# A change to a kernel

A Trainium2 kernel in raw Bass. Each change is traced through the code before it is run; then its result is given, and at the end why.

## The inputs

From the reference program:

~~~python
D_MODEL = 1024
BATCH = 1
SEQ = 256
DEPTH = 2
MIX_WIDTH = D_MODEL
HALF_W = MIX_WIDTH // 2
HEAD_DIM = 64
A_HEADS = HALF_W // (2 * HEAD_DIM)
A_QK_W = A_HEADS * 2 * HEAD_DIM
A_V_W = A_HEADS * 2 * HEAD_DIM
B_HEADS = HALF_W // HEAD_DIM
B_W = B_HEADS * HEAD_DIM
IDX_HEADS = 8
IDX_DIM = 32
DSA_TOPK = 256
C_HEADS = HALF_W // HEAD_DIM
C_W = C_HEADS * HEAD_DIM
MOBA_BLOCK = 256
MOBA_TOPK = 3
S5_GROUP_CH = 16
S5_GROUPS = HALF_W // S5_GROUP_CH
S5_STATE = 64
S5_W = S5_GROUPS * S5_GROUP_CH
ROPE_THETA = 500000.0
ROT_HEAD = HEAD_DIM // 4
ROT_IDX = IDX_DIM // 4
Q_BLOCK = 128
MOBA_QBLOCK = 64
N_GROUPS = 4
EXPERTS_PER_GROUP = 8
N_EXPERTS = N_GROUPS * EXPERTS_PER_GROUP
TOPK_FINE = 2
EXPERT_FF = 512
MOE_BLOCK = 128
NORM_EPS = 1e-6
N_EVEN = (DEPTH + 1) // 2
N_ODD = DEPTH // 2
EVEN_SPLIT = (A_QK_W, A_QK_W, A_V_W, B_W, B_W, B_W, IDX_HEADS * IDX_DIM, IDX_DIM, IDX_HEADS)
EVEN_IN = sum(EVEN_SPLIT)
ODD_SPLIT = (C_W, C_W, C_W, S5_W)
ODD_IN = sum(ODD_SPLIT)
~~~

The reference program's inputs, by name, type and shape:

~~~text
x: float32 [1, 256, 1024]
c: float32 [1, 1024]
ada_w: float32 [2, 1024, 6144]
ada_b: float32 [2, 6144]
moe_wg: float32 [2, 1024, 4]
moe_bg: float32 [2, 4]
moe_we: float32 [2, 1024, 32]
moe_be: float32 [2, 32]
moe_w1: float32 [2, 32, 1024, 512]
moe_w3: float32 [2, 32, 1024, 512]
moe_w2: float32 [2, 32, 512, 1024]
ev_w_in: float32 [1, 1024, 3368]
ev_w_out: float32 [1, 1024, 1024]
a_qn: float32 [1, 64]
a_kn: float32 [1, 64]
a_lq1: float32 [1, 64]
a_lk1: float32 [1, 64]
a_lq2: float32 [1, 64]
a_lk2: float32 [1, 64]
a_subln: float32 [1, 128]
b_qn: float32 [1, 64]
b_kn: float32 [1, 64]
b_idx_kn: float32 [1, 32]
od_w_in: float32 [1, 1024, 2048]
od_w_out: float32 [1, 1024, 1024]
c_qn: float32 [1, 64]
c_kn: float32 [1, 64]
s5_lam_re: float32 [1, 32, 64]
s5_lam_im: float32 [1, 32, 64]
s5_b_re: float32 [1, 32, 64, 16]
s5_b_im: float32 [1, 32, 64, 16]
s5_c_re: float32 [1, 32, 16, 64]
s5_c_im: float32 [1, 32, 16, 64]
s5_d: float32 [1, 32, 16]
s5_log_dt: float32 [1, 32]
s5_glu_w: float32 [1, 512, 512]
s5_glu_b: float32 [1, 512]
~~~

## The kernel

This version passes the check below. Parts that the changes do not touch are left out, as marked.

~~~python
from contextlib import ExitStack
import concourse.bass as bass
from concourse import mybir
F32 = mybir.dt.float32
I32 = mybir.dt.int32
ALU = mybir.AluOpType
ACT = mybir.ActivationFunctionType
AX = mybir.AxisListType.X
P = 128
D = 1024
KD = D // P
TOK = 256
TT = TOK // P
LAYERS = 2
NE, NG, EPG = 32, 4, 8
FF = 512
KF = FF // P
EPS = 1e-6
# ... lines 19 to 32 left out
ROOMS = RING + 2
# ... lines 34 to 52 left out
    slot, fill, old, last, count = [], [], [], {}, [0] * ROOMS
# ... lines 54 to 67 left out
        last[s] = n
# ... lines 69 to 71 left out
GE = 4
# ... lines 73 to 93 left out
def build(nc, a, cst_d, out_d):
    ctx = ExitStack()
    with ctx:
        def sb(name, shape, dt=F32):
            return ctx.enter_context(nc.sbuf_tensor(name, shape, dt))
        def sem(name):
            return ctx.enter_context(nc.semaphore(name))
        ring = sb("ring", [P, RING, SLOT])
        cst = sb("cst", [P, CONST_W])
        xT = sb("xT", [P, KD, TOK])
        hT = sb("hT", [P, KD, TOK])
        htok = sb("htok", [P, TT, D])
        brow = sb("brow", [48 * LAYERS, P])
        modb = sb("modb", [P, LAYERS, 48])
        modc = sb("modc", [P, LAYERS, 48])
# ... lines 109 to 117 left out
        wge = sb("wge", [P, LAYERS, KD, NG + NE])
        bge = sb("bge", [P, LAYERS, NG + NE])
        early = sb("early", [P, SLOT])
        BT = early[:, 0:2048].rearrange("p (a b c d) -> p a b c d", a=2, b=2, c=4)
        CT = early[:, 2048:3072].rearrange("p (a b c) -> p a b c", a=2, b=4)
        K0 = early[:, 3072:3200].rearrange("p (a b) -> p a b", a=4)
        modrow = early[:, 3200:3712]
# ... lines 125 to 129 left out
        rstd = sb("rstd", [P, TOK])
        small = sb("small", [P, 256])
        rankm = sb("rankm", [P, TT, PADE])
# ... lines 133 to 139 stand in the diff
        def C(name):
            lo, hi = CONST_AT[name]
            return cst[:, lo:hi]
        ident, ones, tri = C("ident"), C("ones"), C("tri")
# ... lines 144 to 160 left out
        Bd = s5_room[:, 0:2048].rearrange("p (v j c) -> p v j c", v=4, j=16)
        Cd = s5_room[:, 2048:3072].rearrange("p (v q s) -> p v q s", v=2, q=4)
# ... lines 163 to 196 left out
        sc_sb1 = uT.rearrange("p (a b) c -> p a b c", a=2)
# ... lines 198 to 203 stand in the diff
        Sd = work[:, KD * GE * CH:KD * GE * CH + TT * GE * CH].rearrange("p (t s) -> p t s", t=TT)
# ... lines 205 to 210 stand in the diff
        Sp = y2.rearrange("p (t s) -> p t s", t=TT)
# ... lines 212 to 221 left out
        ROUTER_PARAMS = []
# ... lines 223 to 236 left out
        A4 = ctx.enter_context(nc.psum_tensor("A4", [P, 4, 512], F32))
        B4, B5, B6, B7 = (ctx.enter_context(nc.psum_tensor(f"B{i}", [P, 512], F32)) for i in (4, 5, 6, 7))
        TRB = [B6, B7]
        OB = [B4, B5]
# ... lines 241 to 243 left out
        in_router = [sem(f"in_router{l}") for l in range(LAYERS)]
# ... lines 245 to 249 left out
        ada_done, ada_copied, oa_copied = sem("ada_rows_done"), sem("ada_rows_copied"), sem("a_outputs_copied")
        s5_slot = sem("s5_slot_free")
        sq_ready, ssq_done, var_ready, sd_ready, h_ready = (sem(n) for n in ("sq_ready", "ssq_done", "var_ready", "sd_ready", "h_ready"))
        proj_done, z_ready = sem("proj_done"), sem("z_ready")
        ms_ready, sq_root = sem("ms_ready"), sem("sq_root")
        tr_done, tr_ev = sem("tr_done"), sem("tr_evacuated")
        qk_ready = sem("qk_ready")
        idx_s, idx_relu, idx_acc_s = sem("idx_logits"), sem("idx_relu"), sem("idx_accumulated")
        score, score_read, negmax, expd, attn_ready = (sem(n) for n in ("score", "score_read", "negmax", "exp_done", "attn_ready"))
        pv_done, o_ready = sem("pv_done"), sem("o_ready")
        wout_done, x_upd = sem("wout_done"), sem("x_updated")
# ... lines 261 to 267 stand in the diff
                    return sem(name + tag)
# ... lines 269 to 281 left out
        main = MoeSems("")
        packed_map, packed, packed_dve, packed_act, start_ready, rows_ready = (sem(n) for n in (
            "packed_map_ready", "packed_dispatched", "packed_copied_dve", "packed_copied_act", "starts_ready", "expert_rows_ready"))
        more = [MoeSems(f"_more{l}") for l in range(LAYERS)]
        more_full = [[sem(f"more_full{l}_{m}") for m in range(3)] for l in range(LAYERS)]
        ranks_down = [sem(f"ranks_lowered{l}") for l in range(LAYERS)]
# ... lines 288 to 296 stand in the diff
        gelu_in, gelu_out, gy_ready, glu_done, sig_ready, yo_ready = (sem(n) for n in (
# ... lines 298 to 324 left out
        ORDER = ["x0", "x1", "x2", "x3", "bias", "ada0r0", "ada0c0", "lam", "idx0", "idx1", "ada0r1", "ada0c1",
                 "A0", "A1", "A2", "A3"] + [f"p{j}" for j in range(NA)] + ["ada0r2", "B0", "B1", "B2", "B3", "ada0c2"]
        for j in range(NA + LAG_PT):
            if 0 <= j - LAG_PT:
                ORDER.append(f"p{NA + j - LAG_PT}")
            if j == A_OUT_AT:
# ... lines 331 to 344 stand in the diff
        MORE = TOK // CH - 1
# ... lines 346 to 348 left out
        def more_chunks(eng, l, extra, body, before=None, after=None):
# ... lines 350 to 359 left out
        def _(sp):
            def slot_free(n):
                old = OLD_OF[n]
                if slot(n) == RING and old is None:
# ... lines 364 to 369 stand in the diff
                    if 0 <= old - N_MOE[l] < 3 * NE:
                        e, m = MOE_ORDER[old - N_MOE[l]]
                        sp.wait_ge(main.ab if m < 2 else main.y, NE * l + e + 1 + m // 2)
# ... lines 373 to 437 left out
        def _(pe):
# ... lines 439 to 448 left out
            def tr_unit(name, parts, waits=()):
                for s, v in waits:
                    pe.wait_ge(s, v)
                bank = pass_bank(name)
                for b, src in enumerate(parts):
                    n = src.shape[0]
                    ins = pe.transpose(bank[:, P * b:P * b + n], src, ident[0:n, 0:n])
                ins.then_inc(tr_done, 1)
# ... lines 457 to 484 left out
            def project0_part(i, part):
# ... lines 486 to 493 left out
                if part == 1:
                    ins.then_inc(proj_done, 1)
                    if t == 1:
                        pe.wait_ge(proj_done, g + 1)
                        pe.nop().then_inc(slot_used, 1)
            def sum_squares(q, b):
                pe.wait_ge(sq_ready, 4 * q + b + 1)
                for k in range(2 * b, 2 * b + 2):
                    ins = pe.matmul(B5[:, 0:TOK], ones, htok[:, :, :].rearrange("p t (a b) -> p (t a) b", b=TOK)[:, k, :],
# ... lines 503 to 508 stand in the diff
                for t in range(TT):
                    if done + t >= 2:
                        pe.wait_ge(z_ready, done + t - 1)
                    bank = OB[t]
# ... lines 513 to 518 left out
            def project1(m):
                ch, t = PROJ1[m]
                n, done = n_of(1, "in", 1 + ch), 18 + m
# ... lines 522 to 582 left out
            def out_proj(l, cc, b, first):
# ... lines 584 to 588 left out
                for k in range(4):
                    for f in (2 * b, 2 * b + 1):
                        ins = pe.matmul(A4[:, b, TOK * (f % 2):TOK * (f % 2) + TOK],
                                        slot4(n)[:, k, P * f:P * f + P], hT[:, 4 * cc + k, :],
                                        start=(first and k == 0 and f % 2 == 0), stop=(not first and k == 3),
# ... lines 594 to 629 stand in the diff
                pe.matmul(B5[:, NE:2 * NE], ones, M[0], start=True, stop=False)
# ... lines 631 to 641 stand in the diff
                        pe.wait_ge(packed_map, 2 * l + h + 1)
# ... lines 643 to 676 left out
                def down(sm, q, e1, w):
                    pe.wait_ge(sm.y_lo, e1 + 1)
                    pe.wait_ge(sm.y_hi, e1 + 1)
                    pe.wait_ge(sm.hidT, e1 + 1)
                    for k in range(KF):
                        for m in range(2):
# ... lines 683 to 701 stand in the diff
                    g = G % 2
                    if q < NE:
                        n1, n3 = n_moe(l, q, 0), n_moe(l, q, 1)
                        if q == 0:
                            pe.wait_ge(packed_dve, 4 * l + 2)
# ... lines 707 to 725 left out
                    if q < NE:
                        hidden_transposed(main, q, ebase + q)
# ... lines 728 to 734 stand in the diff
                    sm = more[l]
                    for part in range(NP5):
                        dispatch(sm, 0, part, gb + 1, gb * NP5 + part)
                    pe.wait_ge(sm.disp_ev, gb * NP5 + (NP5 + 1))
                    for j in range(GE):
                        e1 = gb * GE + j
# ... lines 741 to 764 left out
            def direct_term():
                bank = pass_bank("k0")
                pe.wait_ge(tr_ev, U["ct1"] + 1)
                for v in range(2):
                    for q4 in range(4):
                        for jj in range(4):
                            ins = pe.matmul(bank[32 * jj:32 * jj + 32, 32 * q4:32 * q4 + 32], Bd[:, v, 4 * q4 + jj, :],
# ... lines 772 to 784 stand in the diff
                    pe.wait_ge(idx_relu, 2)
# ... lines 786 to 843 left out
            for t in range(TT):
                tr_unit(f"oB{t}", [htok[:, t, 512 + P * b:512 + P * b + P] for b in range(4)], [(o_ready, 3 + t)])
# ... lines 846 to 857 stand in the diff
                    pe.wait_ge(bu_read, q4)
                for v in range(2):
                    for step in range(2):
                        for jj in range(4):
                            ins = pe.matmul(A4[:, jj, STEPS * v:STEPS * v + STEPS], BT[32 * jj:32 * jj + 32, 1 - step, v, q4, :],
                                            uT[32 * jj:32 * jj + 32, q4, step:TOK:2], start=(step == 0), stop=(step == 1),
                                            skip_group_check=True)
# ... lines 865 to 953 left out
        def _(dve):
            count = [0]
            def link(ins):
                count[0] += 1
                ins.then_inc(s_dve, 1)
                dve.wait_ge(s_dve, count[0])
            def tt(out, a0, a1, op):
                link(dve.tensor_tensor(out, a0, a1, op))
# ... lines 962 to 965 left out
            def tell(s, n=1):
                dve.nop().then_inc(s, n)
            roots = [0]
            def rsqrt(x):
                tell(ms_ready)
# ... lines 971 to 978 stand in the diff
                dve.wait_ge(tr_ev, U[done] + 1)
                tt(modc[:, l, lo:hi], modc[:, l, lo:hi], modb[:, l, lo:hi], ALU.add)
# ... lines 981 to 983 left out
            def norm_modulate(q):
# ... lines 985 to 993 stand in the diff
                if q == 0:
                    shift_and_scale(0)
                for h in range(2):
                    if q:
                        tt(hT[:, 4 * h:4 * h + 4, :], xT[:, 4 * h:4 * h + 4, :], rstd[:, :].unsqueeze(1).to_broadcast([P, 4, TOK]), ALU.mult)
                    for k in range(4 * h, 4 * h + 4):
                        ins = dve.tensor_scalar(hT[:, k, :], hT[:, k, :], modc[:, l, 24 * w + 8 + k:24 * w + 9 + k],
                                                modc[:, l, 24 * w + k:24 * w + k + 1], ALU.mult, ALU.add)
                    ins.then_inc(h_ready, 1)
# ... lines 1003 to 1076 left out
            def residual(l, w):
                add_bias(l, 24 * w + 16, 24 * w + 24, f"ada{l}c{1 + w}")
                for b in range(4):
# ... lines 1080 to 1083 left out
                    else:
                        dve.wait_ge(main.comb, (l + 1) * (NE // 2))
                    for f in (2 * b, 2 * b + 1):
                        ins = dve.scalar_tensor_tensor(xT[:, f, :], A4[:, b, TOK * (f % 2):TOK * (f % 2) + TOK],
                                                       modc[:, l, 24 * w + 16 + f:24 * w + 17 + f], xT[:, f, :], ALU.mult, ALU.add)
# ... lines 1089 to 1095 stand in the diff
                for t in range(TT):
                    ins = dve.scalar_tensor_tensor(Sp[:, t, TOK * h:TOK * h + TOK], C("time"), second[:, t, :],
                                                   Sp[:, t, TOK * h:TOK * h + TOK], ALU.is_equal, ALU.add)
                link(ins)
                tell(packed_map)
# ... lines 1101 to 1112 stand in the diff
                g4, e4 = sc[:, :, 8:12], sc[:, :, 12:16]
# ... lines 1114 to 1138 left out
                link(dve.tensor_tensor_scan(start, C("ones")[:, 0:NE], cnt, 0.0, ALU.mult, ALU.add))
# ... lines 1140 to 1144 left out
                stt(second, both, -1.0, first, ALU.add, ALU.subtract)
# ... lines 1146 to 1151 stand in the diff
                dve.tensor_reduce(s2[:, :, 0], dif, AX, ALU.add)
# ... lines 1153 to 1167 left out
            def advanced_outputs():
# ... lines 1169 to 1176 left out
                tt(tb, c_re, aim, ALU.mult)
# ... lines 1178 to 1187 stand in the diff
                        for j in range(GE):
# ... lines 1189 to 1192 left out
                def matrices(sm, col, made):
# ... lines 1194 to 1201 left out
                                                Sd[:, t, :].rearrange("p (e s) -> p e s", e=GE), w, ALU.mult)
# ... lines 1203 to 1210 stand in the diff
                                      silu_a[64:128, :].rearrange("p (q k) -> p q k", k=KF),
                                      B5[64:128, :].rearrange("p (q k) -> p q k", k=KF), ALU.mult).then_inc(sm.hid, 1)
                def copy_y(sm, q, e1):
                    dve.wait_ge(sm.y, e1 + 2)
# ... lines 1215 to 1222 stand in the diff
                combine_matrix(0)
# ... lines 1224 to 1240 left out
                def more_experts(gb, i):
# ... lines 1242 to 1245 left out
                    for j in range(GE):
                        e1 = gb * GE + j
# ... lines 1248 to 1258 left out
            for sm in (main, *more):
# ... lines 1260 to 1266 stand in the diff
            ts(ctmp[:, :], ctmp[:, :], 1.0, None, ALU.add)
# ... lines 1268 to 1401 left out
            out_rows(NA, 0, B5, NA + 4, 512)
# ... lines 1403 to 1409 stand in the diff
            norm_modulate(2)
            def s5_quad(q4):
                dve.wait_ge(bu_done, q4 + 1)
# ... lines 1413 to 1465 left out
            for j, (s, b, t) in enumerate(L1_UNITS):
                softmax_unit(16, j, s, b, t, sc_sb1, prob1)
                if j == 5:
                    dve.wait_ge(gy_ready, 1)
                    dve.wait_ge(sig_ready, 1)
                    dve.tensor_tensor(hT[:, 4:8, :], gy, vv[:, 1], ALU.mult).then_inc(yo_ready, 1)
# ... lines 1472 to 1478 stand in the diff
                dve.tensor_copy(htok[:, 0, 512 * h:512 * h + 512], (B4, B6)[h][:, :]).then_inc(x_ev, 1)
        @block.scalar
        def _(act):
            count = [0]
            def link(ins):
                count[0] += 1
                ins.then_inc(s_act, 1)
                act.wait_ge(s_act, count[0])
# ... lines 1487 to 1494 left out
            def passed(name):
                u = passes[0]
                assert ORDER[u] == name, (ORDER[u], name)
                passes[0] += 1
                act.wait_ge(tr_done, u + 1)
                return TRB[u % 2]
            def tr_evac(name, dst, nb):
                src = passed(name)[:, 0:P * nb].rearrange("p (a b) -> p a b", a=nb)
                act.copy(dst, src).then_inc(tr_ev, 1)
            def ada_evac(l, what):
                if what[0] == "r":
                    act.copy(modrow[:, :], passed(f"ada{l}{what}")[:, :]).then_inc(tr_ev, 1)
                else:
                    r = int(what[1])
                    act.copy(modc[:, l, 16 * r:16 * r + 16].rearrange("p (g b) -> p g b", g=4),
                             passed(f"ada{l}{what}")[:, :].rearrange("p (b g x) -> p g b x", b=4, g=4)[:, :, :, 0]).then_inc(tr_ev, 1)
# ... lines 1511 to 1518 stand in the diff
                w = P * (t + 1)
                act.wait_ge(negmax, u + 1)
                if j >= 2:
                    act.wait_ge(tr_done, U[f"p{u - 2}"] + 1)
                for m in range(2):
                    ins = act.activation(pr[:, u % 2, m, 0:w], buf[:, u % 2, m, 0:w], ACT.Exp,
                                         bias=small[:, 16 + 2 * (u % 4) + m:17 + 2 * (u % 4) + m],
# ... lines 1526 to 1532 left out
            def attention(base, units, buf, pr, pt, before=None, after=None):
                n = len(units)
                for j in range(n + LAG_PT):
# ... lines 1536 to 1540 left out
                        att_pt(base, j - LAG_PT, *units[j - LAG_PT], pt)
# ... lines 1542 to 1555 stand in the diff
                ebase = l * NE
                def silu(sm, q, e1):
                    act.wait_ge(sm.ab, e1 + 1)
                    act.activation(silu_a[64:128, :], B5[0:64, :], ACT.Silu).then_inc(sm.silu, 1)
                def copy_hidT(sm, q, e1):
                    act.wait_ge(sm.hidT_ps, e1 + 1)
                    act.copy(hidTb[:, :, :], B6[:, :].rearrange("p (a b) -> p a b", a=KF)[:, :, P - CH:]).then_inc(sm.hidT, 1)
                def copy_y(sm, q, e1):
                    act.wait_ge(sm.y, e1 + 2)
# ... lines 1565 to 1572 stand in the diff
                    if q < NE:
# ... lines 1574 to 1620 left out
            for q in range(4):
# ... lines 1622 to 1625 left out
                if q == 0:
# ... lines 1627 to 1634 left out
                    act.activation(s5p[:, 10, :], s5p[:, 8, :], ACT.Sin, scale=SIN_SCALE).then_inc(p5_sc, 1)
                if q == 1:
                    for t in range(TT):
                        tr_evac(f"idx{t}", idxT[:, 0:3, P * t:P * t + P], 3)
# ... lines 1639 to 1644 stand in the diff
                    ada_evac(0, "c1")
# ... lines 1646 to 1651 left out
            def rest_of_projections(j):
# ... lines 1653 to 1656 left out
                if j == NA + 1:
                    root(6, small[:, 0:16])
# ... lines 1659 to 1665 stand in the diff
            ada_evac(0, "c2")
# ... lines 1667 to 1672 stand in the diff
                        tr_evac(f"oA{t}", hT[:, 0:4, P * t:P * t + P], 4)
                if j == ADA1_COLS_AT:
                    ada_evac(1, "c0")
# ... lines 1676 to 1690 stand in the diff
            ada_evac(1, "c1")
# ... lines 1692 to 1710 left out
            for h in range(2):
                tr_evac(f"C{2 + h}", qkT1[:, 4 * h:4 * h + 4, P:2 * P], 4)
# ... lines 1713 to 1725 stand in the diff
                link(act.copy(htok[:, 1, 512 * h:512 * h + 512], (B5, B7)[h][:, :]))
                act.dma_start(out_d[0, P:2 * P, 512 * h:512 * h + 512], htok[:, 1, 512 * h:512 * h + 512]).then_inc(out_s, 16)
            act.wait_ge(out_s, 64)
        @block.gpsimd
        def _(pool):
            count = [0]
            def link(ins):
                count[0] += 1
                ins.then_inc(s_pool, 1)
                pool.wait_ge(s_pool, count[0])
# ... lines 1736 to 1741 left out
            def router_parameters(l):
                n = n_of(l, "out", 0)
                pool.wait_ge(slot_full[slot(n)], fills(n))
                for dst, src, slow in ROUTER_PARAMS[l]:
                    pool.dma_start(dst, src, allow_slow_non_contiguous=slow).then_inc(in_router[l], 16)
            pool.wait_ge(s5_slot, 1)
            pool.wait_ge(tr_ev, U["ada0c1"] + 1)
            for dst, src, slow in S5_PARAMS:
# ... lines 1750 to 1755 stand in the diff
                    pool.wait_ge(x_upd, 4)
# ... lines 1757 to 1761 left out
                for v in range(2):
# ... lines 1763 to 1765 left out
                    pool.nop().then_inc(ph_ready, 1)
            def expert_rows(l, e):
                start = pool.value_load(starti[0:1, e:e + 1], min_val=0, max_val=2 * TOK)
                if e > 2:
# ... lines 1770 to 1779 stand in the diff
                for e in range(1, NE):
# ... lines 1781 to 1826 left out
~~~

## The check

Each version is built for the chip and then run in the instruction-level simulator with its race detector on. The run must end, and the outputs must be finite and agree with the reference within bounds. A version can fail by a data race, a semaphore race, a deadlock, NaN or inf, wrong values, a read of memory that it has not written, or a refusal by the build. The simulator fills memory that was never written with NaN and refuses most reads of bytes that still belong to an earlier tile.

## Change 1, to the kernel above

~~~diff
--- before.py
+++ after.py
@@ -133,7 +133,10 @@
         wt = sb("wt", [P, TT, PADE])
         cnti = sb("cnti", [P, LAYERS], I32)
         starti = sb("starti", [P, NE], I32)
-        addup = sb("addup", [P, NG + NE])
+        addup = sb("addup", [P, NG + NE + 1])
+        modp = sb("modp", [P, LAYERS, 2, KD])
+        modpb = sb("modpb", [P, LAYERS, 2, KD])
+        rcol = sb("rcol", [P, TT])
         WORK = 14336
         work = sb("work", [P, WORK])
         rooms = [ring[:, x, :] for x in range(RING)] + [work[:, WORK - SLOT:], early[:, :]]
@@ -198,6 +201,8 @@
         prob1 = c(2, 2, TOK)
         CaT = prob1.rearrange("p a b c -> p (a b c)").rearrange("p (v q s) -> p v q s", v=2, q=4)
         PT1 = c(2, 4, P)
+        mod_d = nc.dram_tensor("mod_rows", (LAYERS, 2, D), F32, kind="Internal").ap()
+        sq2 = work[:, 0:KD * TOK].rearrange("p (a b) -> p a b", b=TOK)
         c = Carve()
         xgp = c(KD, 2 * TOK + CH)
         xgT = work[:, 0:KD * GE * CH].rearrange("p (a b) -> p a b", a=KD).unsqueeze(1)
@@ -205,6 +210,7 @@
         Sw = c(TT, GE * CH)
         SwT = c(2, TOK)
         silu_a = c(FF)
+        shifted = silu_a[:, 0:KD * (NG + NE)]
         hid = c(FF)
         hidTb = c(KF, CH)
         y2 = c(D)
@@ -261,7 +267,10 @@
         lam_s, lam_e = sem("lam_sums"), sem("lam_exps")
         logit_done, route_d, route_e, mask_ready, rank_done = (sem(n) for n in (
             "logit_done", "route_diff", "route_exp", "mask_ready", "rank_done"))
-        logit_sums, logit_room, logit_rows = (sem(n) for n in ("logit_partial_sums", "logit_room", "logit_rows"))
+        logit_sums, logit_rows = sem("logit_sums"), sem("logit_rows")
+        mod_rows, in_modp, in_modpb = sem("mod_rows_written"), sem("in_modp"), sem("in_modpb")
+        scaled, shift_done, shift_read = sem("router_scaled"), sem("shift_logits_done"), sem("shift_logits_read")
+        tok_done, tok_ev, tok_root, rcol_ready = sem("token_rows"), sem("token_rows_copied"), sem("token_roots"), sem("token_norms_ready")
         class MoeSems:
             def __init__(self, tag):
                 def own(name):
@@ -288,9 +297,9 @@
         cnt_ready = sem("chunks_counted")
         more_over, last_banks = sem("more_steps_over"), sem("last_banks_combined")
         out_s = sem("out_written")
-        p5_tr, p5_dt, p5_arg, p5_sc, p5_bt, p5_lam = (sem(n) for n in ("s5_lam_T", "s5_dt", "s5_arg", "s5_sincos", "s5_bt_in", "s5_turns"))
-        ph_ready, tab_ready, bu_done, bu_read, prod_ready, y5_done, tab_used = (sem(n) for n in (
-            "phase_ready", "tab_ready", "bu_done", "bu_read", "prod_ready", "y5_done", "tab_used"))
+        p5_dt, p5_arg, p5_sc, p5_bt = (sem(n) for n in ("s5_dt", "s5_arg", "s5_sincos", "s5_bt_in"))
+        ph_ready, bu_done, bu_read, prod_ready, y5_done = (sem(n) for n in (
+            "phase_ready", "bu_done", "bu_read", "prod_ready", "y5_done"))
         tab_out = [sem(f"table_written{b}") for b in range(4)]
         adv_ready = sem("s5_advanced")
         y5_read, tab_done, in_s5 = sem("y5_read"), sem("tables_written"), sem("in_s5")
@@ -331,14 +340,14 @@
                 ORDER += ["oA0", "oA1"]
             if j == ADA1_COLS_AT:
                 ORDER.append("ada1c0")
-        ORDER += ["oB0", "oB1", "bt0", "bt1", "bt2", "bt3", "ct0", "ct1", "k0", "h0_0", "h0_1", "h0_2", "h0_3", "ada1r1", "ada1c1",
+        ORDER += ["oB0", "oB1", "bt0", "bt1", "bt2", "bt3", "ct0", "ct1", "k0", "ada1r1", "ada1c1",
                   "C0", "C1", "C2", "C3"]
         for j in range(N1 + LAG_PT):
             if 0 <= j - LAG_PT:
                 ORDER.append(f"p{N0 + j - LAG_PT}")
             if j == ADA2_COLS_AT:
                 ORDER.append("ada1c2")
-        ORDER += ["oC0", "oC1", "h1_0", "h1_1", "h1_2", "h1_3"]
+        ORDER += ["oC0", "oC1"]
         U = {name: u for u, name in enumerate(ORDER)}
         def n_maps(s):
             return 1 if s == 0 else 2
@@ -364,6 +373,7 @@
                     sp.wait_ge(pv_done, N0 if n < N_MIX1 else N0 + N1)
                 if slot(n) == RING + 1 and old is None:
                     sp.wait_ge(tr_done, U["ada1c2"] + 1)
+                    sp.wait_ge(mod_rows, 64)
                 if old is None:
                     return
                 for l in range(LAYERS):
@@ -503,6 +513,26 @@
                                     start=(k == 0), stop=(k == KD - 1), skip_group_check=True)
                 if b == 3:
                     ins.then_inc(ssq_done, 1)
+            def router_sums(l, b):
+                pe.wait_ge(sq_ready, 4 * (2 * l + 1) + b + 1)
+                if b == 0:
+                    pe.wait_ge(scaled, l + 1)
+                for k in range(2 * b, 2 * b + 2):
+                    pe.matmul(B5[0:NG + NE, 0:TOK], wge[:, l, k, :], xT[:, k, :],
+                              start=(k == 0), stop=(k == KD - 1), skip_group_check=True)
+                    ins = pe.matmul(B5[64:P, 0:TOK], ones[:, 0:64], sq2[:, k, :],
+                                    start=(k == 0), stop=(k == KD - 1), skip_group_check=True)
+                if b == 3:
+                    ins.then_inc(logit_sums, 1)
+            def router_shift(l):
+                pe.wait_ge(scaled, l + 1)
+                pe.matmul(B4[:, 0:KD * (NG + NE)], ones, shifted, start=True, stop=True).then_inc(shift_done, 1)
+            def token_major(l, h, t):
+                if t == 0:
+                    pe.wait_ge(x_upd, 8 * l + 2 * h + 2)
+                for b in range(4):
+                    ins = pe.transpose(A4[:, 2 * h + t, P * b:P * b + P], xT[:, 4 * h + b, P * t:P * t + P], ident)
+                ins.then_inc(tok_done, 1)
             def project0(ch, n, done):
                 full(n)
                 w = min(512, EV_IN - 512 * ch)
@@ -594,36 +624,27 @@
                                         skip_group_check=True)
                 if not first:
                     ins.then_inc(wout_done, 1)
+                    if b == 1:
+                        router_shift(l)
                     if b:
-                        sum_squares(2 * l + 1, b - 1)
+                        router_sums(l, b - 1)
                     if b == 3:
                         pe.wait_ge(wout_done, 4 * (l + 1))
                         pe.nop().then_inc(slot_used, 1)
-                        sum_squares(2 * l + 1, 3)
+                        token_major(l, 0, 0)
+                        token_major(l, 0, 1)
+                        router_sums(l, 3)
                 elif b == 3:
                     ins.then_inc(slot_used, 1)
             def moe(l):
-                def token_major(h):
-                    for t in range(TT):
-                        tr_unit(f"h{l}_{2 * h + t}", [hT[:, 4 * h + b, P * t:P * t + P] for b in range(4)],
-                                [(h_ready, 2 * (2 * l + 1) + h + 1)])
-                def logit_sum(h):
-                    for k in range(4 * h, 4 * h + 4):
-                        m = k % 2
-                        ins = pe.matmul(B5[64 * m:64 * m + NG + NE, 0:TOK], wge[:, l, k, :], hT[:, k, :],
-                                        start=(k < 2), stop=(k > 5), skip_group_check=True)
-                    return ins
-                pe.wait_ge(in_router[l], 16 * len(ROUTER_PARAMS[l]))
-                pe.wait_ge(h_ready, 2 * (2 * l + 1) + 1)
-                logit_sum(0)
-                token_major(0)
-                pe.wait_ge(h_ready, 2 * (2 * l + 1) + 2)
-                logit_sum(1).then_inc(logit_sums, 1)
+                token_major(l, 1, 0)
                 pe.wait_ge(logit_rows, 2 * l + 2)
                 for t in range(TT):
-                    ins = pe.matmul(B5[:, TOK + 36 * t:TOK + 36 * t + 36], rstd[:, P * t:P * t + P], addup[:, :], start=True, stop=True)
+                    ins = pe.matmul(B5[:, TOK + 37 * t:TOK + 37 * t + 37], rstd[:, P * t:P * t + P], addup[:, :], start=True, stop=True)
                 ins.then_inc(logit_done, 1)
-                token_major(1)
+                token_major(l, 1, 1)
+                if l == 0:
+                    s5_transposes(0)
                 pe.wait_ge(mask_ready, l + 1)
                 M = [rt[:, 0, t, :] for t in range(TT)]
                 pe.matmul(B5[:, 0:NE], tri, M[0], start=True, stop=True)
@@ -631,11 +652,8 @@
                 pe.matmul(B5[:, NE:2 * NE], tri, M[1], start=False, stop=True)
                 pe.matmul(B5[:, 2 * NE:3 * NE], ones, M[0], start=True, stop=False)
                 pe.matmul(B5[:, 2 * NE:3 * NE], ones, M[1], start=False, stop=True).then_inc(rank_done, 1)
-                pe.wait_ge(x_upd, 8 * l + 4)
-                for bank in range(4):
-                    for q in range(4):
-                        ins = pe.matmul(A4[:, bank, P * q:P * q + P], ident, C("cb2")[:, 0:P], start=(q == 0),
-                                        stop=False, skip_group_check=True)
+                if l == 0:
+                    s5_transposes(1)
                 sbase, ebase = l * GROUPS, l * NE
                 def pack(h, part, bank):
                     if part == 0:
@@ -683,19 +701,21 @@
                             ins = pe.matmul(B7[64 * m:64 * m + 64, :], hidTb[:, k, :],
                                             w[:, k, 512 * m:512 * m + 512], start=(k == 0), stop=(k == KF - 1))
                     ins.then_inc(sm.y, 1)
-                def combine(sm, g, q, e1, last=False):
+                def combine(sm, g, q, e1, last=False, begin=False):
                     pe.wait_ge(sm.y_lo, e1 + 2)
                     pe.wait_ge(sm.y_hi, e1 + 2)
                     pr = q // 2
                     for f in range(KD):
                         ins = pe.matmul(A4[:, f // 2, TOK * (f % 2):TOK * (f % 2) + TOK],
                                         y2[:, P * f:P * f + P], SwT[:, pr % 2, :],
-                                        start=False, stop=False, skip_group_check=True)
+                                        start=(begin and f % 2 == 0), stop=False, skip_group_check=True)
                         if last and f in (1, 3, 5):
                             ins.then_inc(last_banks, 1)
                     ins.then_inc(sm.comb, 1)
-                pe.wait_ge(tr_ev, U[f"h{l}_3"] + 1)
+                pe.wait_ge(tok_ev, 4 * l + 4)
                 for part in range(4):
+                    if l == 0 and part == 2:
+                        pe.wait_ge(tr_ev, U["k0"] + 1)
                     pack(0, part, (B4, B5, B6, B7)[part])
                 for q in range(NE + 1):
                     G, j = divmod(q, GE)
@@ -728,7 +748,9 @@
                     if q and q % 2 == 0:
                         Gc = (q - 1) // GE
                         pe.wait_ge(main.disp_ev, sbase + Gc + 2)
-                        combine(main, Gc % 2, q - 1, ebase + q - 1, q == NE)
+                        if q == 2:
+                            pe.wait_ge(tok_ev, 4 * l + 4)
+                        combine(main, Gc % 2, q - 1, ebase + q - 1, q == NE, q == 2)
                     if q == NE - 1:
                         extra = more_needed(pe, l)
                 def more_experts(gb, i):
@@ -772,13 +794,17 @@
                                             CT[:, v, q4, 32 * jj:32 * jj + 32], start=(v == 0 and q4 == 0), stop=(v == 1),
                                             skip_group_check=True)
                 ins.then_inc(tr_done, 1)
-            def s5_transposes():
-                for v in range(4):
-                    tr_unit(f"bt{v}", [Bd[:, v, 4 * q4:4 * q4 + 4, :].rearrange("p a b -> p (a b)") for q4 in range(4)],
-                            [(p5_bt, 1)])
-                for v in range(2):
-                    tr_unit(f"ct{v}", [Cd[:, v, q4, :] for q4 in range(4)])
-                direct_term()
+            def s5_transposes(part):
+                if part == 1:
+                    for v in range(2):
+                        tr_unit(f"bt{2 + v}", [Bd[:, 2 + v, 4 * q4:4 * q4 + 4, :].rearrange("p a b -> p (a b)") for q4 in range(4)])
+                    for v in range(2):
+                        tr_unit(f"ct{v}", [Cd[:, v, q4, :] for q4 in range(4)])
+                    direct_term()
+                else:
+                    for v in range(2):
+                        tr_unit(f"bt{v}", [Bd[:, v, 4 * q4:4 * q4 + 4, :].rearrange("p a b -> p (a b)") for q4 in range(4)],
+                                [(p5_bt, 1)])
             def index_logits(t):
                 pe.wait_ge(tr_ev, U["idx1"] + 1)
                 if t:
@@ -846,12 +872,11 @@
             pe.wait_ge(tr_ev, U["oB1"] + 1)
             for b in range(4):
                 out_proj(0, 1, b, False)
-            s5_transposes()
             moe(0)
             for b in range(4):
                 sum_squares(2, b)
             ada_rows(1, 1)
-            pe.wait_ge(h_ready, 6)
+            pe.wait_ge(h_ready, 4)
             pe.wait_ge(x_upd, 8)
             def s5_input(q4):
                 if q4:
@@ -971,8 +996,7 @@
                 roots[0] += 1
                 dve.wait_ge(sq_root, roots[0])
                 link(dve.reciprocal(x, x))
-            def square(b):
-                sq = htok[:, :, :].rearrange("p t (a b) -> p (t a) b", b=TOK)
+            def square(b, sq=htok[:, :, :].rearrange("p t (a b) -> p (t a) b", b=TOK)):
                 dve.tensor_tensor(sq[:, 2 * b:2 * b + 2, :], xT[:, 2 * b:2 * b + 2, :], xT[:, 2 * b:2 * b + 2, :],
                                   ALU.mult).then_inc(sq_ready, 1)
             def add_bias(l, lo, hi, done):
@@ -985,9 +1009,9 @@
                 l, w = q // 2, q % 2
                 if q:
                     shift_and_scale(q)
-                dve.wait_ge(ssq_done, q + 1)
+                dve.wait_ge(ssq_done, l + 1)
                 dve.tensor_scalar(rstd[:, :], B5[:, 0:TOK], 1.0 / D, EPS, ALU.mult, ALU.add).then_inc(var_ready, 1)
-                dve.wait_ge(sd_ready, q + 1)
+                dve.wait_ge(sd_ready, l + 1)
                 link(dve.reciprocal(rstd[:, :], rstd[:, :]))
                 if q == 0:
                     tt(hT[:, :, :], xT[:, :, :], rstd[:, :].unsqueeze(1).to_broadcast([P, KD, TOK]), ALU.mult)
@@ -1089,7 +1113,15 @@
                     ins.then_inc(x_upd, 1)
                     if (l, w) != (1, 1):
                         dve.wait_ge(x_upd, 4 * (2 * l + w) + b + 1)
-                        square(b)
+                        if w == 0:
+                            square(b, sq2)
+                        else:
+                            square(b)
+                    if w == 0 and b == 2:
+                        dve.wait_ge(shift_done, l + 1)
+                        part = small[:, 200:200 + NG + NE]
+                        link(dve.tensor_reduce(part, B4[:, 0:KD * (NG + NE)].rearrange("p (k c) -> p c k", k=KD), AX, ALU.add))
+                        tt(bge[:, l, :], bge[:, l, :], part, ALU.add)
             def packed_rows(h, first, second):
                 for t in range(TT):
                     link(dve.tensor_scalar(Sp[:, t, TOK * h:TOK * h + TOK], C("time"), float(TOK * h + 1), first[:, t, :], ALU.add, ALU.is_equal))
@@ -1101,12 +1133,15 @@
             def route(l):
                 M, lg, fine, rest, dif, at = (rt[:, q] for q in range(6))
                 dve.wait_ge(logit_sums, l + 1)
-                dve.wait_ge(logit_room, l + 1)
-                dve.tensor_copy(rstd[64:64 + NG + NE, :], B5[64:64 + NG + NE, 0:TOK]).then_inc(logit_rows, 1)
-                dve.wait_ge(in_router[l], 16 * len(ROUTER_PARAMS[l]))
-                dve.wait_ge(logit_done, l + 1)
+                dve.tensor_scalar(rstd[64:P, :], B5[64:P, 0:TOK], 1.0 / D, EPS, ALU.mult, ALU.add).then_inc(logit_rows, 1)
+                dve.wait_ge(tok_root, l + 1)
+                link(dve.reciprocal(rcol[:, :], rcol[:, :]))
+                tell(rcol_ready)
                 L = rt[:, 8:11].rearrange("p a t e -> p (a t e)")[:, 0:72].rearrange("p (t c) -> p t c", t=2)
-                tt(L, B5[:, TOK:TOK + 72].rearrange("p (t c) -> p t c", t=2), bge[:, l, :].unsqueeze(1).to_broadcast([P, TT, 36]), ALU.add)
+                for t in range(TT):
+                    ins = dve.scalar_tensor_tensor(L[:, t, :], B5[:, TOK + 37 * t:TOK + 37 * t + NG + NE], rcol[:, t:t + 1],
+                                                   bge[:, l, :], ALU.mult, ALU.add)
+                link(ins)
                 co, fi = L[:, :, 0:NG], L[:, :, NG:]
                 sc = rt[:, 12]
                 mx, k1, first, both, second, second_hi, s2, s4 = (sc[:, :, q:q + 1] for q in range(8))
@@ -1146,6 +1181,7 @@
                 packed_rows(0, first, second)
                 ts(second_hi, second, -float(TOK), None, ALU.add)
                 packed_rows(1, first, second_hi)
+                dve.memset(xgp[:, :, 2 * TOK:], 0.0)
                 dve.tensor_copy(starti[:, :], start).then_inc(start_ready, 1)
                 dve.wait_ge(route_e, l + 1)
                 tt(dif, dif, M, ALU.mult)
@@ -1178,10 +1214,8 @@
                 link(dve.tensor_tensor(a_im, ta, tb, ALU.subtract))
                 tell(adv_ready)
             def moe(l):
-                dve.memset(rstd[:, :], 0.0).then_inc(logit_room, 1)
+                route(l)
                 dve.memset(hid[0:64, :], 0.0)
-                dve.memset(xgp[:, :, 2 * TOK:], 0.0)
-                route(l)
                 ebase, mbase, sbase = l * NE, l * TT * GROUPS, l * GROUPS
                 def combine_matrix(G):
                     for t in range(TT):
@@ -1203,8 +1237,13 @@
                     ins.then_inc(sm.ready, 1)
                 def copy_dispatched(sm, g, part, before, bank=B4):
                     dve.wait_ge(sm.disp, before + 1)
-                    dst = xgT[:, g, 2 * part:2 * part + 2, :] if part < 4 else SwT[:, :, :]
-                    dve.tensor_copy(dst, bank[:, :].rearrange("p (a b) -> p a b", a=2)).then_inc(sm.disp_ev, 1)
+                    if part < 4:
+                        for f in (2 * part, 2 * part + 1):
+                            ins = dve.tensor_scalar(xgT[:, g, f, :], bank[:, 256 * (f % 2):256 * (f % 2) + 256],
+                                                    modp[:, l, 1, f:f + 1], modp[:, l, 0, f:f + 1], ALU.mult, ALU.add)
+                    else:
+                        ins = dve.tensor_copy(SwT[:, :, :], bank[:, :].rearrange("p (a b) -> p a b", a=2))
+                    ins.then_inc(sm.disp_ev, 1)
                 def gated(sm, q, e1):
                     dve.wait_ge(sm.silu, e1 + 1)
                     dve.tensor_tensor(hid[64:128, :].rearrange("p (k q) -> p q k", k=KF),
@@ -1215,8 +1254,11 @@
                     dve.tensor_copy(y2[64 * (q % 2):64 * (q % 2) + 64, 0:512], B7[0:64, :]).then_inc(sm.y_lo, 1)
                 def copy_packed(h, part):
                     dve.wait_ge(packed, 8 * l + 4 * h + part + 1)
-                    dve.tensor_copy(xgp[:, 2 * part:2 * part + 2, TOK * h:TOK * h + TOK],
-                                    (B4, B5, B6, B7, B4, B6, B7, B4)[4 * h + part][:, :].rearrange("p (a b) -> p a b", a=2)).then_inc(packed_dve, 1)
+                    bank = (B4, B5, B6, B7, B4, B6, B7, B4)[4 * h + part]
+                    for f in (2 * part, 2 * part + 1):
+                        ins = dve.tensor_scalar(xgp[:, f, TOK * h:TOK * h + TOK], bank[:, TOK * (f % 2):TOK * (f % 2) + TOK],
+                                                modp[:, l, 1, f:f + 1], modp[:, l, 0, f:f + 1], ALU.mult, ALU.add)
+                    ins.then_inc(packed_dve, 1)
                 for part in (0, 2):
                     copy_packed(0, part)
                 count_chunks(l)
@@ -1260,7 +1302,8 @@
                 for s in (sm.disp_ev, sm.hid, sm.y_lo):
                     tell(s)
             dve.wait_ge(in_cst, 16)
-            dve.tensor_tensor(addup[:, :], ident[:, 0:NG + NE], ident[:, 64:64 + NG + NE], ALU.add)
+            dve.tensor_copy(addup[:, 0:NG + NE], ident[:, 0:NG + NE])
+            dve.tensor_copy(addup[:, NG + NE:], ident[:, 64:65])
             dve.memset(rankm[:, :, NE:], -1.0)
             dve.memset(wt[:, :, NE:], 0.0)
             dve.wait_ge(c_exp, 1)
@@ -1403,7 +1446,6 @@
             s5_matrices()
             out_rows(NA, 1, B4, NA + 8, 512)
             residual(0, 0)
-            norm_modulate(1)
             moe(0)
             for b in range(STAGED):
                 dve.wait_ge(tab_out[b], 16 * (PIECES // STAGED))
@@ -1472,7 +1514,6 @@
             out_rows(16, 0, OB[0], 20, 0)
             out_rows(16, 1, OB[1], 24, 0)
             residual(1, 0)
-            norm_modulate(3)
             moe(1)
             for h in range(2):
                 dve.wait_ge(x_tr, 2 * h + 1)
@@ -1511,8 +1552,12 @@
             def root(n, x):
                 act.wait_ge(ms_ready, n)
                 act.activation(x, x, ACT.Sqrt).then_inc(sq_root, 1)
-            def norm_root(q):
-                act.wait_ge(var_ready, q + 1)
+            def mod_row_out(l, w, done):
+                act.wait_ge(*done)
+                act.dma_start(mod_d[l, w].rearrange("(g n) -> g n", g=2),
+                              modrow[64 - 64 * w:128 - 64 * w:32, :]).then_inc(mod_rows, 16)
+            def norm_root(l):
+                act.wait_ge(var_ready, l + 1)
                 act.activation(rstd[:, :], rstd[:, :], ACT.Sqrt).then_inc(sd_ready, 1)
             def att_exp(base, j, s, b, t, buf, pr):
                 u = base + j
@@ -1542,14 +1587,24 @@
                     if after:
                         after(j)
             def moe(l):
+                act.activation(small[:, 199:200], ones[:, 0:1], ACT.Sqrt)
+                act.wait_ge(logit_sums, l + 1)
+                act.copy(rstd[0:NG + NE, :], B5[0:NG + NE, 0:TOK]).then_inc(logit_rows, 1)
+                act.wait_ge(logit_done, l + 1)
+                act.activation(rcol[:, :], B5[:, TOK + 36:TOK + 74:37], ACT.Sqrt).then_inc(tok_root, 1)
+                act.wait_ge(rcol_ready, l + 1)
                 for h in range(2):
                     for t in range(TT):
-                        src = passed(f"h{l}_{2 * h + t}")[:, :].rearrange("p (q k) -> p q k", k=KD)
-                        act.copy(htok[:, t, :].rearrange("p (k q) -> p q k", k=KD)[:, 64 * h:64 * h + 64, :], src).then_inc(tr_ev, 1)
-                    if h == 0:
-                        act.wait_ge(logit_sums, l + 1)
-                        act.wait_ge(logit_room, l + 1)
-                        act.copy(rstd[0:NG + NE, :], B5[0:NG + NE, 0:TOK]).then_inc(logit_rows, 1)
+                        act.wait_ge(tok_done, 4 * l + 2 * h + t + 1)
+                        act.activation(htok[:, t, :].rearrange("p (k q) -> p q k", k=KD)[:, 64 * h:64 * h + 64, :],
+                                       A4[:, 2 * h + t, :].rearrange("p (q k) -> p q k", k=KD), ACT.Identity,
+                                       scale=rcol[:, t:t + 1]).then_inc(tok_ev, 1)
+                if l == 0:
+                    for v in range(4):
+                        tr_evac(f"bt{v}", BT[:, v // 2, v % 2], 4)
+                    for v in range(2):
+                        tr_evac(f"ct{v}", CT[:, v], 4)
+                    tr_evac("k0", K0[:, :, :].rearrange("p a b -> p (a b)").unsqueeze(1), 1)
                 act.wait_ge(route_d, l + 1)
                 link(act.activation(rt[:, 12, :, 12:16], rt[:, 12, :, 12:16], ACT.Exp))
                 act.activation(rt[:, 4], rt[:, 4], ACT.Exp).then_inc(route_e, 1)
@@ -1565,8 +1620,11 @@
                     act.copy(y2[64 * (q % 2):64 * (q % 2) + 64, 512:1024], B7[64:128, :]).then_inc(sm.y_hi, 1)
                 def copy_packed(h, part):
                     act.wait_ge(packed, 8 * l + 4 * h + part + 1)
-                    act.copy(xgp[:, 2 * part:2 * part + 2, TOK * h:TOK * h + TOK],
-                             (B4, B5, B6, B7, B4, B6, B7, B4)[4 * h + part][:, :].rearrange("p (a b) -> p a b", a=2)).then_inc(packed_act, 1)
+                    bank = (B4, B5, B6, B7, B4, B6, B7, B4)[4 * h + part]
+                    for f in (2 * part, 2 * part + 1):
+                        ins = act.activation(xgp[:, f, TOK * h:TOK * h + TOK], bank[:, TOK * (f % 2):TOK * (f % 2) + TOK], ACT.Identity,
+                                             scale=modp[:, l, 1, f:f + 1], bias=modp[:, l, 0, f:f + 1])
+                    ins.then_inc(packed_act, 1)
                 for part in (1, 3):
                     copy_packed(0, part)
                 for q in range(NE + 1):
@@ -1639,6 +1697,7 @@
                     index_relu(0)
                     index_relu(1)
                     ada_evac(0, "r1")
+                    mod_row_out(0, 0, (tr_ev, U["ada0r1"] + 1))
                     index_relu(2)
                     index_relu(3)
                 if q == 2:
@@ -1659,7 +1718,9 @@
             attention(0, A_UNITS, sc_sb, prob_a, PT, before=rest_of_projections)
             z_evac(*WOVEN[5])
             root(7, small[:, 0:16])
+            act.wait_ge(mod_rows, 16)
             ada_evac(0, "r2")
+            mod_row_out(0, 1, (tr_ev, U["ada0r2"] + 1))
             qk_evac("B", 8, 0)
             root(8, small[:, 0:4])
             qk_evac("B", 8, 1)
@@ -1667,6 +1728,7 @@
             def beside_b(j):
                 if j == 5:
                     act.wait_ge(ada_done, 4)
+                    act.wait_ge(mod_rows, 32)
                     act.copy(modrow[:, :], B4[:, :]).then_inc(ada_copied, 1)
                 if j == A_OUT_AT:
                     for t in range(TT):
@@ -1676,15 +1738,10 @@
             attention(NA, B_UNITS, sc_sb, prob_b, PT, after=beside_b)
             for t in range(TT):
                 tr_evac(f"oB{t}", hT[:, 4:8, P * t:P * t + P], 4)
+            moe(0)
             norm_root(1)
-            for v in range(4):
-                tr_evac(f"bt{v}", BT[:, v // 2, v % 2], 4)
-            for v in range(2):
-                tr_evac(f"ct{v}", CT[:, v], 4)
-            tr_evac("k0", K0[:, :, :].rearrange("p a b -> p (a b)").unsqueeze(1), 1)
-            moe(0)
-            norm_root(2)
             ada_evac(1, "r1")
+            mod_row_out(1, 0, (tr_ev, U["ada1r1"] + 1))
             for f in range(4):
                 act.wait_ge(proj_done, 15 + f)
                 act.copy(uT[:, f, :], OB[1 - f % 2][:, 0:TOK]).then_inc(z_ready, 1)
@@ -1713,13 +1770,14 @@
             def beside_c(j):
                 if j == 5:
                     act.wait_ge(ada_done, 6)
+                    act.wait_ge(mod_rows, 48)
                     act.copy(modrow[:, :], B5[:, :]).then_inc(ada_copied, 1)
+                    mod_row_out(1, 1, (ada_copied, 2))
                 if j == ADA2_COLS_AT:
                     ada_evac(1, "c2")
             attention(N0, L1_UNITS, sc_sb1, prob1, PT1, after=beside_c)
             for t in range(TT):
                 tr_evac(f"oC{t}", hT[:, 0:4, P * t:P * t + P], 4)
-            norm_root(3)
             moe(1)
             for h in range(2):
                 act.wait_ge(x_tr, 2 * h + 2)
@@ -1750,6 +1808,23 @@
                 pool.dma_start(dst, src, allow_slow_non_contiguous=slow).then_inc(in_s5, 16)
             for dst, src, slow in ROUTER_PARAMS[0]:
                 pool.dma_start(dst, src, allow_slow_non_contiguous=slow).then_inc(in_router[0], 16)
+            def router_matrix(l):
+                pool.dma_start(modpb[:, l], a["ada_b"][l, 3 * D:5 * D].rearrange("(s p k) -> p s k", s=2, p=P)).then_inc(in_modpb, 16)
+                pool.wait_ge(mod_rows, 32 * (l + 1))
+                pool.dma_start(modp[:, l], mod_d[l].rearrange("s (p k) -> p s k", p=P)).then_inc(in_modp, 16)
+                pool.wait_ge(tr_ev, U[f"ada{l}c2"] + 1)
+                link(pool.tensor_tensor(modc[:, l, 24:40], modc[:, l, 24:40], modb[:, l, 24:40], ALU.add))
+                pool.wait_ge(in_modpb, 16 * (l + 1))
+                link(pool.tensor_scalar(modpb[:, l, 1], modpb[:, l, 1], 1.0, None, ALU.add))
+                pool.wait_ge(in_modp, 16 * (l + 1))
+                link(pool.tensor_tensor(modp[:, l], modp[:, l], modpb[:, l], ALU.add))
+                pool.wait_ge(in_router[l], 16 * len(ROUTER_PARAMS[l]))
+                pool.wait_ge(wout_done, 4 * l + 1)
+                rows = wge[:, l, :, :]
+                sh, sc = (modc[:, l, q:q + KD].unsqueeze(2).to_broadcast([P, KD, NG + NE]) for q in (24, 32))
+                link(pool.tensor_tensor(shifted.rearrange("p (k c) -> p k c", k=KD), rows, sh, ALU.mult))
+                link(pool.tensor_tensor(rows, rows, sc, ALU.mult))
+                pool.nop().then_inc(scaled, 1)
             TURN = 7
             def phases(u):
                 if u == 0:
@@ -1770,10 +1845,11 @@
                     pool.wait_ge(main.ab, NE * l + e - 1)
                 pool.tensor_copy(xge[:, e % 2], xgp[:, :, bass.ds(start, CH)]).then_inc(rows_ready, 1)
             for l in range(LAYERS):
+                if l == 1:
+                    router_parameters(1)
+                router_matrix(l)
                 if l == 0:
                     phases(0)
-                else:
-                    router_parameters(1)
                 pool.wait_ge(start_ready, l + 1)
                 pool.wait_ge(packed_dve, 4 * l + 4)
                 pool.wait_ge(packed_act, 4 * l + 4)
~~~

### Trace

1. Hunks in order.
   - SBUF: `addup` becomes [P,37]; `modp`, `modpb` (2·2·8 columns each) and `rcol` [P,2] are new.
   - `mod_d` in DRAM; `sq2` = work[0:2048]; `shifted` = silu_a[0:288].
   - Semaphores: `logit_room` and three S5 names go; ten names come.
   - ORDER loses `h0_*` and `h1_*`. Filling the `early` room also waits `mod_rows` 64.
   - PE: `router_sums` (B5), `router_shift` (B4), `token_major` (A4); zero matmuls on A4 go; `combine` gets `begin`; S5 transposes move into `moe(0)`.
   - DVE: `norm_modulate(1)` and `(3)` go; squares go to `sq2`; `bge` gets the shift term; `route` scales by `rcol`; modulation is applied on the PSUM copies.
   - ACT: rows to `mod_d`, token roots, scaled evacuations. Pool: `router_matrix`.

2. Growth is 4+128+128+8 = 268 bytes a partition, small. The semaphore total cannot be formed from the printed lines; the net growth is 6. Uses of the removed S5 semaphore names would have to be in lines left out.

3. `modrow` layout. `ada_evac` for columns reads offset 0 of each 32-group, so row 32g in round r holds 2048r+512g onward. Shift 3072:4096 is r=1, g=2,3, partitions 64 and 96: `modrow[64:128:32]`. Scale 4096:5120 is r=2, partitions 0 and 32: `modrow[0:64:32]`. The partition step sits in dim 0 of a DMA, the only dim from which the Trainium skill says the DGE takes the partition.

4. Is `modrow` overwritten while being sent? Before `r2`: `mod_rows` 16. Before ada1's row copy: 32. The copy beside C waits 48. Before each wait only the counted DMAs are out, so completions of 16 cannot mix. Pool waits 32(l+1); the third DMA is issued only after ACT has passed 32, so 32 means two landed. SP waits 64 before filling `early`. Closed.

5. Pool's `modp[:, l]` takes channel 8p+k for column k. Does that match htok? ACT writes A4 column 8q+k of half h to htok column 128k+64h+q, so chunk f, partition p is channel 8p+f. `modp[:, l, 1, f]` is scale plus one and `[.., 0, f]` shift. It matches. Empty columns of `xgT` become the shift instead of 0; they are finite and meet zero combine weights.

6. `router_matrix` multiplies `wge` by modc[32:40]. `add_bias` adds `modb`; whether 1.0 is already in `modb` or is added in `shift_and_scale` is left out (981 to 983). Pool adds only `modb`, while for the freshly loaded `modpb` it adds 1.0 explicitly. With 1.0 in `modb` the two are consistent. The printed lines do not settle it. Columns 24:40 meet neither `residual`'s 16:24 nor 40:48; ACT's writes of them precede tr_ev of c2.

7. Cycle through Pool? Pool waits `wout_done` 4l+1, given by PE at b=0. PE waits `scaled` at b=1. DVE waits `shift_done` at b==2. PE at b=3 runs router_sums(2), needing `sq_ready` 4(2l+1)+3: 7 for l=0, 15 for l=1. DVE's squares give 5..8 and 13..16 in those residuals. `phases(0)` comes after `router_matrix(0)`, and it waits `x_upd` 4 anyway. No cycle.

8. Overlaps. `shifted` is written after wout_done 4l+1, hence after the output transposes and their ACT copies, so the attention buffers are finished. silu_a itself is written much later, after `sm.ab`. `sq2` lies in xgp; the tail memset now follows `logit_sums`, after which PE no longer reads sq2, and precedes `start_ready` on the same strict FIFO DVE queue, ahead of Pool's read. 

9. Bd and Cd live in `s5_room`, whose place is left out, and they are now read later. In the old code DVE's memsets of `hid` and the xgp tails carried no printed wait on the S5 transposes, which suggests the room is not there. For Sp, `shifted` and ring reuse the lines do not decide it. `s5_slot_free` suggests a ring slot, but that remains unseen.

10. B5. Logit sums go to partitions 0:36 (quadrants 0 and 1), squares to 64:128 (quadrants 2 and 3), with separate starts at k=0. By the Trainium skill's PSUM page, `first_mm` clears bank × written quadrants, so neither group clears the other. ACT reads 0:36 while DVE reads 64:128: different quadrants, which that page allows. PE's next write waits `logit_rows` 2l+2.

11. Is rstd ever NaN in the add-up matmul now that its memset is gone? Rows 36:64 hold values from `norm_modulate(0)` or `(2)`, finite; `addup` has zeros there. Row 64 holds mean square plus EPS, picked by `ident[:, 64:65]`. Columns 256+37t+36 are 292 and 329; ACT's slice 292:330:37 gives both. ACT finishes with B5 before `tok_root`, and DVE reads it afterwards. Width ends at 330 < 512. The root's reciprocal is linked, then `rcol_ready` is told.

12. Formula: rstd·(x·(W·s)) + Σ shift·W + b. B4 holds 288 columns; the reduce over k gives 36. `bge` was loaded before `scaled`, since Pool waits `in_router`; `shift_done` carries that to DVE. Is small[200:236] free? Printed uses are 0:24 and the new 199; others are left out.

13. A4. `token_major(l,0,·)` writes banks 0 and 1 after x_upd 8l+2, when DVE has read them and updated xT 0..3. Half 1 waits 8l+4 and uses banks 2 and 3. At q=2 `combine` waits tok_ev 4l+4 and starts on even f: each bank is cleared once, and the odd f finds clear bits and overwrites. Later calls have start=False and add. The zero matmuls are not missed.

14. The moved S5 units in layer 0. PE: token_major(1,1), bt0, bt1, wait `mask_ready`, rank, bt2.. k0. ACT: four token copies, then bt0..k0, then `route_d`. Could DVE need ACT's exponentials before `mask_ready`? The printed `wait_ge(route_e, l+1)` follows `start_ready`, and the packed maps before it need rank results, which need the mask. PE's bt2 needs bt0's copy, which ACT reaches after `rcol_ready`. That rests on DVE's `tok_root`, already met. No cycle. B6/B7: packs 2 and 3 wait tr_ev of k0. B4 and B5: pack part 0 waits `packed_map`, after DVE's reads.

15. Counts after removing the norms: h_ready reaches 2 then 4, PE waits 4. ssq_done, var_ready and sd_ready reach 2 for norm 2, matching l+1; `norm_root(1)` now follows moe(0) on ACT. tok_ev and tok_done are 4 per layer.

16. modp readers: DVE is ordered by `shift_done`, ACT by `logit_sums`, both after Pool's linked add and `scaled`. ACT's htok write follows tok_done, issued after the oB/oC transposes; squares no longer occupy htok there. Engine and operand kinds are legal: Pool touches SBUF only, DMAs touch SBUF and DRAM only.

17. Weighing: no fault follows from the printed lines. The riskiest new access is DVE's and ACT's writing xgp over `sq2`, closed by `dve.wait_ge(logit_sums, l + 1)` and ACT's same wait. Residual risk lies in the unseen place of `s5_room`, the unseen +1 in modc, and the semaphore total. The forecast is a pass.

Verdict before the run: it passes the check (chance of passing: 75 in 100).

### Result

The version passed the check. It also gave the right result on a Trainium2 chip.

## Why change 1 passed

A near version failed with a data race:

~~~text
PsumBankConflict: PSUM bank conflict (core 0): PE WRITE(B7) and the earlier Activation READ(B7) both use PSUM bank 7, partitions 0-31, and nothing orders them: the earlier instruction is Activation instruction #127 and engine PE is only synchronized with Activation instructions through #126.
Prior Instruction I-7948 : ACT TensorCopy wait:S[tr_done]>=50 out=[dt.float32@early_set+3072:[[4096, 128], [1, 128]]] in=[dt.float32@B7_set:[[512, 128], [1, 128]]]  update:S[tr_evacuated]++1
[cut]
~~~

From that version to this one:

~~~diff
--- before.py
+++ after.py
@@ -715,4 +715,6 @@
                 pe.wait_ge(tok_ev, 4 * l + 4)
                 for part in range(4):
+                    if l == 0 and part == 2:
+                        pe.wait_ge(tr_ev, U["k0"] + 1)
                     pack(0, part, (B4, B5, B6, B7)[part])
                 for q in range(NE + 1):
~~~

The change moves layer 0's S5 units into `moe(0)`. ACT now drains the four token banks first and `bt0` to `k0` after them. The old gate before the packs, `tr_ev` of `h{l}_3`, came after `k0` in ORDER, so it covered that copy. Its replacement, `pe.wait_ge(tok_ev, 4 * l + 4)`, is met before ACT reaches `k0`.

What keeps this right is `if l == 0 and part == 2: pe.wait_ge(tr_ev, U["k0"] + 1)`, ahead of the packs into B6 and B7.

The near version lacks exactly those two lines. Its message shows ACT's copy, waiting `tr_done` 50, from B7 into `early` at 3072, which is `K0`. So U["k0"] is 49 and its odd parity gives `TRB[1]`, B7. The PE write is likely `pack(0, 3, B7)`; the message prints only the prior instruction. PE was synchronised with ACT through #126, the copy was #127: `direct_term` waits only for `ct1`, so that wait covers B6 and not B7.

The rule is in the message and the Trainium skill's PSUM page: two engines on one bank and quadrant must be ordered. In layer 1 no S5 copy follows the token copies, so `tok_ev` 8 also covers the earlier `oC` copies.

The trace in hindsight. The forecast was right. Step 14 decided it: "packs 2 and 3 wait tr_ev of k0", though it did not say that `tok_ev` leaves `k0` uncovered.

Step 1 is false in "three S5 names go": four go, `p5_tr`, `p5_lam`, `tab_ready`, `tab_used`. Step 2 is false in "the net growth is 6": ten names come and five go with `logit_room`, so it is 5.

Steps 6, 9 and 12 rested on left-out lines: the 1.0 in `modb`, the place of `s5_room`, and small[200:236]. The pass in the simulator and the right result on the chip settle these doubts for this kernel, and the semaphore total too.

To carry over. When transposes are moved behind other evacuations on the reading engine, check for each PSUM bank that the writer's next wait counts the last read of that bank, not an earlier copy on the same engine.
